# A change to a kernel

A Trainium2 kernel in Tile. Each change is traced through the code before it is run; then its result is given, and at the end why.

## The inputs

From the reference program:

~~~python
D_MODEL = 1024
BATCH = 1
SEQ = 512
DEPTH = 2
DEC_BATCH = 8
DEC_SEQ = 16
PAST_LEN = 512
CHUNK = 64
D_MIX = D_MODEL
D_LRU = D_MIX // 4
LRU_HEADS = 4
LRU_BLOCK = D_LRU // LRU_HEADS
CONV_W = 4
LRU_C = 8.0
D_SSM = D_MIX // 4
SSM_GROUP = 16
SSM_GROUPS = D_SSM // SSM_GROUP
SSM_STATE = 64
HEAD_DIM = 64
N_Q_HEADS = (D_MIX // 2) // HEAD_DIM
N_KV_HEADS = 2
GQA_GROUP = N_Q_HEADS // N_KV_HEADS
D_ATT = N_Q_HEADS * HEAD_DIM
D_KV = N_KV_HEADS * HEAD_DIM
WINDOW = 128
BAND_PREV = WINDOW // CHUNK
ROPE_THETA = 10000.0
D_IN = 2 * D_LRU + D_SSM + D_ATT + 2 * D_KV
D_FF = 4 * D_MODEL
RMS_EPS = 1e-6
NEG_INF = -1e30
kernel_name = "hybrid_rglru_s5_swa_stream_step"
F32 = jnp.float32
~~~

The reference program's inputs, by name, type and shape:

~~~text
x_prompt: float32 [1, 512, 1024]
x_sample: float32 [8, 16, 1024]
cache_conv_a: float32 [2, 8, 3, 256]
state_lru: float32 [2, 8, 256]
state_ssm_re: float32 [2, 8, 16, 64]
state_ssm_im: float32 [2, 8, 16, 64]
cache_k: float32 [2, 8, 128, 2, 64]
cache_v: float32 [2, 8, 128, 2, 64]
norm1: float32 [2, 1024]
w_in: float32 [2, 1024, 1536]
conv_w: float32 [2, 4, 256]
conv_b: float32 [2, 256]
w_rg: float32 [2, 4, 64, 64]
b_rg: float32 [2, 256]
w_ig: float32 [2, 4, 64, 64]
b_ig: float32 [2, 256]
lru_lambda: float32 [2, 256]
ssm_a_re: float32 [2, 16, 64]
ssm_a_im: float32 [2, 16, 64]
ssm_b_re: float32 [2, 16, 64, 16]
ssm_b_im: float32 [2, 16, 64, 16]
ssm_c_re: float32 [2, 16, 16, 64]
ssm_c_im: float32 [2, 16, 16, 64]
ssm_d: float32 [2, 256]
ssm_log_dt: float32 [2, 16]
w_glu: float32 [2, 256, 256]
b_glu: float32 [2, 256]
attn_sinks: float32 [2, 8]
w_out: float32 [2, 1024, 1024]
norm2: float32 [2, 1024]
w_up: float32 [2, 1024, 4096]
w_down: float32 [2, 4096, 1024]
norm_f: float32 [1024]
~~~

## The kernel

This version passes the check below. Parts that the changes do not touch are left out, as marked.

~~~python
import math
from contextlib import ExitStack
import numpy as np
import concourse.bass as bass
import concourse.tile as tile
from concourse import mybir
from concourse._compat import with_exitstack
from concourse.masks import make_identity
F32 = mybir.dt.float32
F32R = mybir.dt.float32r
I32 = mybir.dt.int32
AF = mybir.ActivationFunctionType
OP = mybir.AluOpType
AX = mybir.AxisListType
DM = 1024
NG = 320
DEPTH = 2
PAST = 512
_INS = [
    "x_prompt", "x_sample", "cache_conv_a", "state_lru", "state_ssm_re", "state_ssm_im", "cache_k", "cache_v",
    "norm1", "w_in", "conv_w", "conv_b", "w_rg", "b_rg", "w_ig", "b_ig", "lru_lambda",
    "ssm_a_re", "ssm_a_im", "ssm_b_re", "ssm_b_im", "ssm_c_re", "ssm_c_im", "ssm_d", "ssm_log_dt",
    "w_glu", "b_glu", "attn_sinks", "w_out", "norm2", "w_up", "w_down", "norm_f",
]
_OUTS = [
    ("yT", (2, 128, 8, 320)), ("coll", (2, 128, 2, 36)), ("send", (2, 128, 144)),
    ("kp", (2, 128, 128)), ("vp", (2, 128, 128)), ("ks", (2, 2, 128, 64)), ("vs", (2, 2, 128, 64)),
]
def _rope_tables():
# ... lines 30 to 32 left out
    for g in range(2):
        pos[g, :256] = 256 * g + np.arange(256)
        pos[g, 256:] = PAST + np.tile(np.arange(16), 4)
# ... lines 36 to 41 left out
def _cols(a):
    a = np.asarray(a)
    return a.reshape(-1, 128).T
_SM = ["norm1", "norm2", "conv_w", "conv_b", "b_rg", "b_ig", "lru_lambda", "ssm_d", "b_glu", "norm_f"]
def _layout(inputs):
    I = {n: np.asarray(inputs[n]) for n in _INS}
    A = {}
# ... lines 49 to 51 left out
    def tiles(w):
        return w.reshape(8, 128, -1, 128).transpose(2, 1, 0, 3)
# ... lines 54 to 56 left out
    orow = np.concatenate([np.arange(512), 512 + qcol - 768])
    A["w_in"] = np.stack([tiles(I["w_in"][l][:, ccol]) for l in range(DEPTH)])
    A["w_out"] = np.stack([tiles(I["w_out"][l][orow]) for l in range(DEPTH)])
    A["w_up"] = np.stack([tiles(I["w_up"][l]) for l in range(DEPTH)])
    A["w_down"] = np.stack([np.stack([tiles(I["w_down"][l][1024 * c:1024 * c + 1024]) for c in range(4)]) for l in range(DEPTH)])
    sm = [_cols(I[n]) for n in _SM]
    dup = lambda v: np.concatenate([v, v], 0)
    sm.append(dup(I["ssm_a_re"].reshape(32, 64).T))
    sm.append(dup(I["ssm_a_im"].reshape(32, 64).T))
    sm.append(np.broadcast_to(I["ssm_log_dt"].reshape(1, 32), (128, 32)))
    cc = np.concatenate([I["cache_conv_a"].reshape(48, 256), I["state_lru"].reshape(16, 256)], 0)
    sm.append(cc.reshape(64, 2, 128).transpose(2, 1, 0).reshape(128, 128))
    sk = I["attn_sinks"].reshape(2, 4, 2)
    sm.append(np.repeat(sk.transpose(2, 0, 1).reshape(2, 8), 64, 0))
    sm.append(np.repeat(I["attn_sinks"].T, 16, 0))
    st = np.concatenate([I["state_ssm_re"], I["state_ssm_im"]], -1)
    sm.append(st.transpose(3, 0, 1, 2).reshape(128, 256))
    A["sm"] = np.concatenate(sm, 1)
    br, bi = (I[n].transpose(0, 2, 1, 3).reshape(2, 64, 256) for n in ("ssm_b_re", "ssm_b_im"))
    cr, ci = (I[n].transpose(0, 3, 1, 2).reshape(2, 64, 256) for n in ("ssm_c_re", "ssm_c_im"))
    st = lambda u, v: np.concatenate([u, v], 1)
    A["bc"] = np.stack([st(br, bi), st(bi, br), st(cr, ci), st(ci, cr)], 2)
    gate = np.zeros((DEPTH, 128, 2, 2, 128), np.float32)
# ... lines 80 to 89 left out
def _returned(R):
# ... lines 91 to 95 left out
    conv_s, conv_p = coll[:, 9:33].reshape(2, 8, 3, 256), coll[:, 33:36].reshape(2, 1, 3, 256)
    send = R["send"].transpose(0, 2, 1)
    ss, sp = send[:, 0:128].reshape(2, 8, 16, 128), send[:, 128:144].reshape(2, 1, 16, 128)
    k_p = R["kp"].transpose(0, 2, 1).reshape(2, 1, 128, 2, 64)
    v_p = R["vp"].reshape(2, 1, 128, 2, 64)
# ... lines 101 to 105 left out
    def __init__(self, t):
        self.t = t
    def at(self, off, *shape, parts=128):
        n = 1
        for s in shape:
            n *= s
        v = self.t[0:parts, off:off + n]
        if len(shape) == 2:
            v = v.rearrange("p (a b) -> p a b", b=shape[1])
        elif len(shape) == 3:
            v = v.rearrange("p (a b c) -> p a b c", b=shape[1], c=shape[2])
        elif len(shape) == 4:
            v = v.rearrange("p (a b c d) -> p a b c d", b=shape[1], c=shape[2], d=shape[3])
        return v
@with_exitstack
def encoder_kernel(ctx: ExitStack, tc: tile.TileContext, a, o):
    nc = tc.nc
    PE, V, S, G = nc.tensor, nc.vector, nc.scalar, nc.gpsimd
    mm = PE.matmul
    tt = V.tensor_tensor
    act = S.activation
    def gcopy(out, in_):
        return G.tensor_scalar(out, in_, 1.0, 0.0, OP.mult, OP.add)
    def pool(name, bufs, **kw):
        return ctx.enter_context(tc.tile_pool(name=name, bufs=bufs, **kw))
# ... lines 131 to 136 left out
    def bank(tag):
        return pm.tile([128, 512], F32, tag=tag, name=tag, bufs=banks[tag])
    def bank3(tag, b, c):
        return bank(tag)[:, 0:b * c].rearrange("p (b c) -> p b c", c=c)
    def transpose(out, in_):
        n = in_.shape[0]
        PE.transpose(out, in_, ident[0:n, 0:n])
    def bigr():
        return big.tile([128, 8, 2, NG], F32R, tag="big", name="bigr")
    def bigf():
        return big.tile([128, 5192], F32, tag="big", name="bigf")
    ident = cst.tile([128, 128], F32, name="ident")
    make_identity(nc, ident)
    ones = cst.tile([128, 1], F32, name="ones")
    G.memset(ones, 1.0 / DM)
    act(cst.tile([128, 1], F32, name="early"), ones, AF.Exp)
    sgn = cst.tile([128, 1], F32, name="sgn")
    G.memset(sgn[0:64], -1.0)
    G.memset(sgn[64:128], 1.0)
    msg = cst.tile([128, 1], F32, name="msg")
    G.memset(msg[0:64], 1.0)
    G.memset(msg[64:128], -1.0)
    xT = cst.tile([128, 2, 8, NG], F32, name="xT")
    sm = cst.tile([128, a["sm"].shape[1]], F32, name="sm")
# ... lines 161 to 171 left out
    nskp = cst.tile([128, 2, 4], F32, name="nskp")
    nsks = cst.tile([128, 2], F32, name="nsks")
    hcols = cst.tile([128, 12], F32, name="hcols")
    l2sp = cst.tile([128, 2, 4], F32, name="l2sp")
    Mm = cst.tile([128, 8, 4, 16], F32, name="Mm")
    G.memset(Mm, 0.0)
    tab = cst.tile([128, 3840], F32, name="tab")
    setup = [bigf(), 0]
    def stile(parts, *shape):
        n = 1
        for v in shape:
            n *= v
        v = Carve(setup[0]).at(setup[1], *shape, parts=parts)
        setup[1] += n
        return v
    def dma(out, in_):
        return nc.sync.dma_start(out, in_)
    def wload(src, n):
        raw = wp.tile([128, 4, 128], F32, tag="raw", name="raw", bufs=4)
        dma(raw, src[:, 4 * n:4 * n + 4])
        return raw
    def wunit(src, raws=None):
        out = []
        for n in range(2):
            raw = raws[n] if raws else wload(src, n)
            h = wp.tile([128, 4, 128], F32R, tag="wh", name="wh")
            l = wp.tile([128, 4, 128], F32R, tag="wl", name="wl", bufs=4)
            act(h, raw, AF.Copy)
            tt(l, raw, h.bitcast(F32), OP.subtract)
            out.append((h, l))
        return out
    def wfull(src, raws=None):
        if raws:
            return raws
        l = wp.tile([128, 4, 128], F32R, tag="wl", name="wl", bufs=4).bitcast(F32)
        h = wload(src, 0)
        dma(l, src[:, 4:8])
        return h, l
    class Unit:
        def __init__(self, src, prods, norm=None, full=False, raws=None):
            self.src, self.prods, self.norm, self.full, self.raws = src, prods, norm, full, raws
            self.w = self.mid = None
        def load(self):
            if self.w is None:
                self.w = wfull(self.src, self.raws) if self.full else wunit(self.src, self.raws)
        def half(self, pt, m, n):
            for k in range(4 * n, 4 * n + 4):
                if self.full:
                    mm(pt, lhsT=self.w[n][:, k % 4], rhs=m[:, k], start=k == 0, stop=k == 7)
                else:
                    h, l = self.w[n]
                    mm(pt, lhsT=h[:, k % 4], rhs=m[:, k, 0], start=k == 0, stop=False)
                    mm(pt, lhsT=h[:, k % 4], rhs=m[:, k, 1], start=False, stop=False)
                    mm(pt, lhsT=l[:, k % 4], rhs=m[:, k, 0], start=False, stop=k == 7)
    def stream(items):
        items = list(items)
        units = [i for i in items if isinstance(i, Unit)]
        wait, late = [], []
        def clear(all_=False):
            for f in late:
                f()
            late.clear()
            while wait and (wait[0][0].norm is None or wait[0][0].norm.r is not None):
                unit, evac, pt = wait.pop(0)
                more = evac(pt)
                if more is not None:
                    late.append(more)
        for it in items:
            if not isinstance(it, Unit):
                it()
                continue
            it.load()
            n = units.index(it) + 1
            if n < len(units):
                units[n].load()
            for m, evac in it.prods:
                m = m() if callable(m) else m
                pt = bank("mm")[:, 0:NG]
                for half in range(2):
                    it.half(pt, m, half)
                    if half == 0:
                        if it.mid:
                            it.mid()
                            it.mid = None
                        clear()
                    yield
                wait.append((it, evac, pt))
            it.w = None
        clear()
        clear()
        assert not wait
    def run(*gens):
        for g in gens:
            for _ in g:
                pass
    def chain(*gens):
        for g in gens:
            yield from g
    def later(f):
        yield from f()
    def weave(steps, weights, fill, m):
        done, w, total = 0, 0, sum(weights)
        for v in weights:
            next(steps, None)
            w += v
            while done < int(w * m / total + 1e-6):
                next(fill, None)
                done += 1
    def turns(fill, m):
        for _ in range(m):
            next(fill, None)
    class Norm:
        def __init__(self, g, gain, full=False):
            self.g, self.gain, self.full = g, gain, full
            if full:
                c = Carve(bigf())
                self.h, self.sq = c.at(0, 8, NG), c.at(8 * NG, 8, NG)
            else:
                self.h = bigr() if gain is not None else None
            self.ss = tp.tile([128, NG], F32, tag="ss", name="ss", bufs=1)
            self.todo, self.r = [], None
        def scaled(self, k):
            x = xT[:, self.g, k]
            if self.full:
                V.tensor_scalar(self.h[:, k], x, self.gain(k), None, OP.mult)
            elif self.gain is not None:
                c = self.gain(k)
                act(self.h[:, k, 0], x, AF.Copy, scale=c)
                V.scalar_tensor_tensor(self.h[:, k, 1], x, c, self.h[:, k, 0].bitcast(F32), OP.mult, OP.subtract)
        def square(self, k):
            x = xT[:, self.g, k]
            if self.full and self.g == 0:
                act(self.sq[:, k], x, AF.Square)
                if k == 0:
                    V.tensor_scalar(self.sq[:, 0], self.sq[:, 0], 1e-6 * DM / 128, None, OP.add)
                self.todo.append((self.sq[:, k], k == 0, k == 7))
            elif k == 0:
                act(self.ss, x, AF.Square)
            else:
                sq = tp.tile([128, NG], F32, tag="sq", name="sq", bufs=1)
                tail = self.gain is None and k > 5
                if tail:
                    tt(sq, x, x, OP.mult)
                else:
                    act(sq, x, AF.Square)
                if k == 7 and tail:
                    self.todo.append((sq, False, True))
                elif k == 7 or tail:
                    V.scalar_tensor_tensor(self.ss, self.ss, 1e-6 * DM / 128, sq, OP.add, OP.add)
                    self.todo.append((self.ss, True, not tail))
                else:
                    G.tensor_tensor(self.ss, self.ss, sq, OP.add)
        def sums(self, v, start, stop):
            if start:
                self.bank = bank("fin")
            for i, t0 in enumerate((0, 128, 192)):
                mm(self.bank[:, 320 + i:321 + i], lhsT=v[:, t0:t0 + 128], rhs=ones, start=start and i == 0, stop=stop and i == 2)
        def flush(self):
            for t in self.todo:
                self.sums(*t)
            self.todo = []
        def add(self, k):
            self.scaled(k)
            self.square(k)
        def rsqrt(self):
            x = self.bank[:, 320:323]
            w = tp.tile([128, 2, 3], F32, tag="rsq", name="rsq", bufs=2)
            wi = tp.tile([128, 3], I32, tag="rsqi", name="rsqi", bufs=2)
# ... lines 340 to 350 left out
        def finish(self):
            with tc.high_priority():
                self.r = self.broadcast(self.rsqrt())
        def broadcast(self, y):
            b = self.bank[:, 0:NG]
            for i, (t0, p0) in enumerate(((0, 0), (128, 0), (256, 64))):
                n = 128 - p0
                mm(b[:, t0:t0 + n], lhsT=y[p0:128, i:i + 1].to_broadcast([n, 128]), rhs=ident[p0:128, p0:128], start=True, stop=True)
            r = tp.tile([128, NG], F32, tag="r", name="r", bufs=2)
            act(r, b, AF.Copy, scale=0.375)
            return r
    def small_prep():
        for n, name in enumerate(("b_rg", "b_ig", "b_glu")):
            V.tensor_scalar(hcols[:, 4 * n:4 * n + 4], cols[:, W[name]:W[name] + 4], 0.5, None, OP.mult)
        V.tensor_scalar(nskp, skp, -1.0, None, OP.mult)
        V.tensor_scalar(nsks, sks, -1.0, None, OP.mult)
# ... lines 367 to 382 left out
    def lru_const():
        lam = cols[:, W["lru_lambda"]:W["lru_lambda"] + 4]
        w = stile(128, 4, 4)
        z, z2, p, mx = (w[:, i] for i in range(4))
        both = stile(128, 2, 36)
        ab, y = both[:, 0, 0:4], both[:, 1, 0:4]
        V.tensor_scalar(mx, lam, -1.0, 0.0, OP.mult, OP.max)
        V.scalar_tensor_tensor(ab, lam, -1.0, lam, OP.mult, OP.min)
        V.tensor_copy(both[:, 0, 4:36], cT[:, 64:96])
        exp_small(both[:, 1], both[:, 0], 36)
        V.tensor_scalar(z, y, 2.0, None, OP.add)
        V.reciprocal(z, z)
        tt(z, z, y, OP.mult)
        tt(z2, z, z, OP.mult)
        V.tensor_scalar(p, z2, 1.0 / 15, 1.0 / 13, OP.mult, OP.add)
        for c in (1.0 / 11, 1.0 / 9, 1.0 / 7, 1.0 / 5, 1.0 / 3, 1.0):
            tt(p, p, z2, OP.mult)
            V.tensor_scalar(p, p, c, None, OP.add)
        tt(p, p, z, OP.mult)
        V.scalar_tensor_tensor(p, p, 2.0, mx, OP.mult, OP.add)
        V.tensor_scalar(l2sp[:, 0], p, -4.0, None, OP.mult)
        V.tensor_scalar(l2sp[:, 1], p, 2.0, None, OP.mult)
        return both[:, 1, 4:36]
    s5s = cst.tile([128, 9, 32], F32, name="s5s")
    AR, AIS, C4, S4, RHO, A4R, A4I, FR, FIS = (s5s[:, i] for i in range(9))
    def s5_small(dt):
        lr, li = cT[:, 0:32], cT[:, 32:64]
        w = stile(128, 13, 32)
        x, mag, th, k, r, ar, c1, sn, ai, den, t1, t2, nr = (w[:, i] for i in range(13))
        tt(x, lr, dt, OP.mult)
        exp_small(mag, x, 32)
        tt(th, li, dt, OP.mult)
        V.tensor_scalar(k, th, 0.15915494309189535, 12582912.0, OP.mult, OP.add)
        V.tensor_scalar(k, k, 12582912.0, None, OP.subtract)
        V.scalar_tensor_tensor(r, k, -6.28125, th, OP.mult, OP.add)
        V.scalar_tensor_tensor(r, k, -1.93500518798828125e-3, r, OP.mult, OP.add)
        V.scalar_tensor_tensor(r, k, -3.0199159819e-7, r, OP.mult, OP.add)
        V.tensor_scalar(r, r, -3.1415925, 3.1415925, OP.max, OP.min)
        act(sn, r, AF.Sin)
        act(ar, r, AF.Abs)
        V.tensor_scalar(ar, ar, -1.0, 1.57079632679, OP.mult, OP.add)
        act(c1, ar, AF.Sin)
        tt(AR, mag, c1, OP.mult)
        tt(ai, mag, sn, OP.mult)
        V.tensor_scalar(AIS, ai, sgn, None, OP.mult)
        tt(den, lr, lr, OP.mult)
        tt(t1, li, li, OP.mult)
        tt(den, den, t1, OP.add)
        V.reciprocal(den, den)
        V.tensor_scalar(nr, AR, -1.0, None, OP.add)
        tt(t1, nr, lr, OP.mult)
        tt(t2, ai, li, OP.mult)
        tt(t1, t1, t2, OP.add)
        tt(FR, t1, den, OP.mult)
        tt(t1, ai, lr, OP.mult)
        tt(t2, nr, li, OP.mult)
        tt(t1, t1, t2, OP.subtract)
        tt(t1, t1, den, OP.mult)
        V.tensor_scalar(FIS, t1, sgn, None, OP.mult)
        for _ in range(2):
            tt(t1, sn, c1, OP.mult)
            tt(t2, sn, sn, OP.mult)
            V.tensor_scalar(c1, t2, -2.0, 1.0, OP.mult, OP.add)
            V.tensor_scalar(sn, t1, 2.0, None, OP.mult)
        V.tensor_copy(C4, c1)
        V.scalar_tensor_tensor(S4, sn, -1.0, sgn.to_broadcast([128, 32]), OP.mult, OP.mult)
        tt(t1, mag, mag, OP.mult)
        tt(RHO, t1, t1, OP.mult)
        tt(A4R, RHO, C4, OP.mult)
        V.scalar_tensor_tensor(A4I, RHO, -1.0, S4, OP.mult, OP.mult)
    def cmul(eng, out, jout, wr, wis, z, jz, tmp, conj=False):
        A, B = (OP.subtract, OP.add) if conj else (OP.add, OP.subtract)
        eng.tensor_tensor(tmp, wis, jz, OP.mult)
        eng.tensor_tensor(out, wr, z, OP.mult)
        eng.tensor_tensor(out, out, tmp, A)
        if jout is not None:
            eng.tensor_tensor(tmp, wis, z, OP.mult)
            eng.tensor_tensor(jout, wr, jz, OP.mult)
            eng.tensor_tensor(jout, jout, tmp, B)
    def s5_const(L, K):
# ... lines 463 to 465 left out
        K["B"] = cst.tile([128, 8, 128], F32, name="Bm")
        K["C"] = cst.tile([128, 16, 4, 16], F32, name="Cm")
        K["M"] = Mm
        lay = lambda t: t[:, 16 * L:16 * L + 16]
        ar, ais, fr, fis = (lay(t).unsqueeze(2).to_broadcast([128, 16, 16]) for t in (AR, AIS, FR, FIS))
        pk = lambda t: t.rearrange("p (k r) c -> p k r c", r=2)
        bst, jb, r0, r1, tm = (c.at(256 * i, 16, 16) for i in range(5))
        Rp = c.at(1280, 8, 2, 4, 16)
        slot = lambda s: Rp[:, :, :, s]
        w4 = lambda t: pk(t)
        dma(c.at(0, 512), a["bc"][L, :, 0:2].rearrange("p a b -> p (a b)"))
        dma(c.at(3072, 512), a["bc"][L, :, 2:4].rearrange("p a b -> p (a b)"))
# ... lines 478 to 482 left out
        for q in range(2):
            b = bank3("sm", 4, 128)
            for i in range(4):
                transpose(b[:, i], Rp[:, 4 * q + i].rearrange("p r s c -> p (r s c)"))
            act(K["B"][:, 4 * q:4 * q + 4], b, AF.Copy)
        v0, v1, tm = (c.at(2304 + 256 * i, 16, 16) for i in range(3))
        cc, jc = (c.at(3072 + 256 * i, 16, 16) for i in range(2))
# ... lines 490 to 496 left out
        M = K["M"]
# ... lines 498 to 502 left out
        for p in (0, 64):
            act(M[p:p + 64, :, 3], b[p:p + 64, :, p // 64], AF.Copy)
            for t in range(3):
                dma(M[p:p + 16 * t + 16, :, t], M[p + 48 - 16 * t:p + 64, :, 3])
# ... lines 507 to 509 left out
        G.memset(s1[:, :, 0:1], 0.0)
        gcopy(cos[:, :, 1], lay(C4))
        gcopy(s1[:, :, 1], lay(S4))
        n = 2
        while n < 64:
# ... lines 515 to 524 left out
            t1, t2 = tmp[:, :, 0:m], tmp[:, :, 32:32 + m]
            cb, sb = cm_.to_broadcast([128, 16, m]), sm_.to_broadcast([128, 16, m])
            c0, s0 = cos[:, :, 1:n], s1[:, :, 1:n]
            c1, sd = cos[:, :, n + 1:2 * n], s1[:, :, n + 1:2 * n]
# ... lines 529 to 535 left out
        for t in (cos, s1):
            V.tensor_copy(t[:, :, 64:80].rearrange("p g (b n) -> p g b n", n=4),
                          t[:, :, 0:4].unsqueeze(2).to_broadcast([128, 16, 4, 4]))
        V.tensor_copy(rho, lay(RHO).unsqueeze(2).to_broadcast([128, 16, 80]))
        G.memset(rho[:, :, 0:1], 0.0)
        G.memset(rho[:, :, 64:80:4], 0.0)
    def layer_small(L, P):
        gg = cst.tile([128, 1024], F32, tag="gg", name="gg")
        dma(gg, a["gg"][L])
        P["bd"] = [gg[:, 256 * n:256 * n + 256].rearrange("p (t c) -> p t c", t=2) for n in range(2)]
        P["wglu"] = gg[:, 512:1024].rearrange("p (k c) -> p k c", k=2)
        P["s0"] = s0v[:, L]
        P["coll"] = cst.tile([128, 2, 36], F32, tag="coll", name="coll")
        P["send"] = cst.tile([128, 144], F32, tag="send", name="send")
        P["S5"] = {}
        yield from s5_const(L, P["S5"])
    def gelu2(eng, out, x):
        w = tp.tile([128, NG], F32, tag="gw", name="gw", bufs=1)
        act(w, x, AF.Square, scale=math.sqrt(0.044715))
        eng.scalar_tensor_tensor(w, w, 1.0, x, OP.add, OP.mult)
        act(w, w, AF.Tanh, scale=0.7978845608028654)
        V.scalar_tensor_tensor(out, w, 1.0, x, OP.add, OP.mult)
    class Proj:
        pass
    def in_alloc(q, *names):
        sh = {"uap": (2, 336), "ub": (2, NG), "q": (4, 256), "qS": (4, 4, 16), "ga": (2, NG), "kS": (64,), "vS": (64,)}
        for n in names:
            if not hasattr(q, n):
                setattr(q, n, tp.tile([128, *sh[n]], F32, tag=n, name=n, bufs=2 if n in ("ub", "q", "qS") else 1))
    def in_evac(L, P, g, q, kind, i, pt):
        r = q.r
        in_alloc(q, *{"ua": ("uap",), "k": ("kS",), "v": ("vS",), "q": ("q", "qS")}.get(kind, (kind,)))
        early = q.early[kind] if kind in q.early else 0
        if kind == "ub" and i < early:
            act(q.ub[:, i], pt, AF.Copy)
            G.tensor_tensor(q.ub[:, i], q.ub[:, i], r, OP.mult)
        elif kind == "ua" and i < early:
            u = q.uap[:, i]
            v = u[:, 259:335].rearrange("p (b t) -> p b t", t=19)[:, :, 3:19]
            act(u[:, 3:259], pt[:, 0:256], AF.Copy)
            act(v, pt[:, 256:320].rearrange("p (b t) -> p b t", t=16), AF.Copy)
            G.tensor_tensor(u[:, 3:259], u[:, 3:259], r[:, 0:256], OP.mult)
            G.tensor_tensor(v, v, r[:, 256:320].rearrange("p (b t) -> p b t", t=16), OP.mult)
        elif kind == "ua":
            u = q.uap[:, i]
            tt(u[:, 3:259], pt[:, 0:256], r[:, 0:256], OP.mult)
            tt(u[:, 259:335].rearrange("p (b t) -> p b t", t=19)[:, :, 3:19],
               pt[:, 256:320].rearrange("p (b t) -> p b t", t=16), r[:, 256:320].rearrange("p (b t) -> p b t", t=16), OP.mult)
        elif kind == "ub":
            tt(q.ub[:, i], pt, r, OP.mult)
        elif kind == "ga":
            t = tp.tile([128, NG], F32, tag="t", name="t", bufs=2)
            tt(t, pt, r, OP.mult)
            gelu2(V, q.ga[:, i], t)
        elif kind == "v":
            vT = tp.tile([128, NG], F32, tag="t", name="t", bufs=2)
            tt(vT, pt, r, OP.mult)
            gcopy(q.vS, vT[:, 256:320])
            def turn():
                b = bank3("sm", 2, 128)
                for j in range(2):
                    transpose(b[:, j], vT[:, 128 * j:128 * j + 128])
                act(kvs[L]["vt"][:, 2 * g:2 * g + 2], b, AF.Copy)
            return turn
        else:
            sw = tp.tile([128, NG], F32, tag="sw", name="sw", bufs=2)
            for p in range(0, 128, 64):
                act(sw[p:p + 32], pt[p + 32:p + 64], AF.Copy)
                act(sw[p + 32:p + 64], pt[p:p + 32], AF.Copy)
            G.tensor_tensor(sw, sw, q.sinr, OP.mult)
            if kind == "q":
                t = tp.tile([128, NG], F32, tag="t", name="t", bufs=2)
                tt(t, pt, q.cosr, OP.mult)
                tt(q.q[:, i], t[:, 0:256], sw[:, 0:256], OP.add)
                v4 = lambda z: z[:, 256:320].rearrange("p (b t) -> p b t", t=16)
                tt(q.qS[:, :, i], v4(t), v4(sw), OP.add)
            else:
                t = tp.tile([128, NG], F32, tag="t", name="t", bufs=2)
                tt(t, pt, q.cosr, OP.mult)
                tt(kvs[L]["kT"][:, 256 * g:256 * g + 256], t[:, 0:256], sw[:, 0:256], OP.add)
                tt(q.kS, t[:, 256:320], sw[:, 256:320], OP.add)
    kvs = {}
    def in_proj(L, g, norm, q, raws=None):
        w_in = a["w_in"][L]
        units = [("ua", 0), ("ua", 1), ("ub", 0), ("ub", 1), ("k", 0), ("v", 0)]
        units += [("q", i) for i in range(4)] + [("ga", 0), ("ga", 1)]
        order = (4, 5, 6, 7, 8, 9, 0, 1, 2, 3, 10, 11) if L == 0 and g == 0 else range(12)
        def begin():
            if g == 0:
                kvs[L] = {"kT": cst.tile([128, 512], F32, tag="kT", name="kT"), "vt": cst.tile([128, 4, 128], F32, tag="vt", name="vt")}
            q.early = {"ua": 2, "ub": 2} if L == 0 and g == 0 else {"ua": 2}
        def factors():
            norm.finish()
            q.r = norm.r
            cs = tp.tile([128, 2, NG], F32, tag="cs", name="cs", bufs=1)
            q.cosr, q.sinr = cs[:, 0], cs[:, 1]
            dma(cs, a["rope"][g])
            for t in (q.cosr, q.sinr):
                G.tensor_tensor(t, t, q.r, OP.mult)
        def evac(kind, i):
            def f(pt):
                with tc.high_priority():
                    return in_evac(L, None, g, q, kind, i, pt)
            return f
        items = [Unit(w_in[n], [(lambda: norm.h, evac(*units[n]))], norm, norm.full, raws if n == order[0] else None) for n in order]
        items[1].mid, items[2].mid = norm.flush, factors
        return [begin] + items
    def lru(L, P, g, q, mix, c):
        u = q.uap
        LP = 332
        us = u[:, :, 259:335].rearrange("p c (b t) -> p c b t", t=19)
        if g == 0:
            G.memset(u[:, :, 0:3], 0.0)
        else:
            gcopy(u[:, :, 0:3], P["coll"][:, :, 33:36])
        gcopy(us[:, :, :, 0:3], ccT[:, :, 24 * L + 12 * g:24 * L + 12 * g + 12].rearrange("p c (b t) -> p c b t", t=3))
        col = lambda name, n: cols[:, W[name] + n:W[name] + n + 1]
        x2, t2, i2 = (c.at(3200 + 2 * LP * n, 2, LP) for n in range(3))
        for ct in range(2):
            xc, t_, i_ = x2[:, ct], t2[:, ct], i2[:, ct]
            act(xc, u[:, ct, 0:LP], AF.Identity, scale=col("conv_w", 8 * L + ct), bias=col("conv_b", 2 * L + ct))
            for j in range(1, 4):
                V.scalar_tensor_tensor(xc, u[:, ct, j:j + LP], col("conv_w", 8 * L + 2 * j + ct), xc, OP.mult, OP.add)
            gcopy(P["coll"][:, ct, 9 + 12 * g:21 + 12 * g].rearrange("p (b t) -> p b t", t=3), us[:, ct, :, 16:19])
            gcopy(P["coll"][:, ct, 33:36], u[:, ct, 256:259])
        for ct in range(2):
            xc, t_, i_ = x2[:, ct], t2[:, ct], i2[:, ct]
            yield
            for n, dst in enumerate((t_, i_)):
                b = bank("sm")[:, 0:LP]
                mm(b, lhsT=P["bd"][n][:, ct], rhs=xc, start=True, stop=True)
                act(dst, b, AF.Tanh, scale=0.5, bias=hcols[:, 4 * n + 2 * L + ct:4 * n + 2 * L + ct + 1])
            V.scalar_tensor_tensor(i_, i_, 1.0, xc, OP.add, OP.mult)
            a_ = xc
            ns, sp = (l2sp[:, n, 2 * L + ct:2 * L + ct + 1] for n in range(2))
            act(a_, t_, AF.Exp, scale=ns, bias=ns)
            act(t_, t_, AF.Tanh, scale=sp, bias=sp)
        yield
        act(t2, t2, AF.Sqrt, scale=0.25)
        V.scalar_tensor_tensor(t2, x2, 1.0, t2, OP.add, OP.mult)
        tt(i2, i2, t2, OP.mult)
        G.memset(x2[:, :, 258:LP:19], 0.0)
        gcopy(i2[:, :, 258:LP:19], ccT[:, :, 48 + 8 * L + 4 * g:48 + 8 * L + 4 * g + 4])
        h = t2
        for ct in range(2):
            init = 0.0 if g == 0 else P["coll"][:, ct, 8:9]
            V.tensor_tensor_scan(h[:, ct], x2[:, ct], i2[:, ct], init, OP.mult, OP.add)
        gcopy(P["coll"][:, :, 8:9], h[:, :, 255:256])
        hs = h[:, :, 256:332].rearrange("p c (b t) -> p c b t", t=19)[:, :, :, 3:19]
        gcopy(P["coll"][:, :, 4 * g:4 * g + 4], hs[:, :, :, 15])
        ov = i2[:, :, 0:NG]
        G.tensor_tensor(ov[:, :, 0:256], h[:, :, 0:256], q.ga[:, :, 0:256], OP.mult)
        G.tensor_tensor(ov[:, :, 256:320].rearrange("p c (b t) -> p c b t", t=16), hs,
                        q.ga[:, :, 256:320].rearrange("p c (b t) -> p c b t", t=16), OP.mult)
        mix = mix()
        act(mix[:, 0:2, 0], ov, AF.Copy, scale=0.5)
        V.scalar_tensor_tensor(mix[:, 0:2, 1], ov, 0.5, mix[:, 0:2, 0].bitcast(F32), OP.mult, OP.subtract)
        if g == 1:
            dma(o["coll"][L], P["coll"])
    def s5(L, P, g, q, mix, c):
        K = P["S5"]
        u = q.ub
        D, J, Us, zz = c.at(0, 16, 80), c.at(1280, 16, 80), c.at(2560, 2, 4, 80), c.at(2560, 2, NG)
        f = lambda t: t.rearrange("p g n -> p (g n)")
        col = lambda name, n: cols[:, W[name] + n:W[name] + n + 1]
        bl, e, je = (tp.tile([128, 16, 5], F32, tag=n, name=n) for n in ("bl", "se", "sj"))
        cts = [(ct, slice(8 * ct, 8 * ct + 8)) for ct in range(2)]
        for ct, gs in cts:
# ... lines 704 to 707 left out
            for t in range(4):
                transpose(b[:, t], u[:, ct, t::4])
            act(u2.rearrange("p g t c -> p t g c"), b.rearrange("p t (g c) -> p t g c", c=16), AF.Copy)
        for ct, gs in cts:
            yield
# ... lines 713 to 717 left out
        for ct, gs in cts:
            yield
            d, jz = D[:, gs], J[:, gs]
            bs = [bank3("sm", 4, 80) for r in range(2)]
            for k in range(4):
                for r, p in enumerate((slice(0, 64), slice(64, 128))):
                    mm(bs[r][:, k], lhsT=K["B"][p, 4 * ct + k], rhs=Us[p, ct, k], start=True, stop=True)
            for r, b in enumerate(bs):
                ev = lambda t: t[:, r::2]
                act(ev(bl[:, gs]), b[:, :, 63:80:4], AF.Copy)
                sw = ev(jz)
                for h in range(2):
                    act(sw[64 * h:64 * h + 64], b[64 - 64 * h:128 - 64 * h], AF.Copy)
                tt(ev(d)[:, :, 1:80], b[:, :, 0:79], ev(K["cos"][:, gs])[:, :, 1:80], OP.mult)
        if g == 0:
            G.memset(D[:, :, 0:1], 0.0)
        else:
            gcopy(D[:, :, 0:1], P["send"][:, 128:144].unsqueeze(2))
        for ct, gs in cts:
            d, jz = D[:, gs], J[:, gs]
            cos, s1, rho = (K[n][:, gs] for n in ("cos", "s1", "rho"))
            G.tensor_tensor(jz[:, :, 0:79], jz[:, :, 0:79], s1[:, :, 1:80], OP.mult)
            G.tensor_tensor(d[:, :, 1:80], d[:, :, 1:80], jz[:, :, 0:79], OP.add)
            gcopy(d[:, :, 64:80:4].rearrange("p g b -> p b g"), P["s0"][:, 4 * g:4 * g + 4, gs])
            V.tensor_tensor_scan(f(d), f(rho), f(d), 0.0, OP.mult, OP.add)
            for h in range(2):
                act(jz[64 * h:64 * h + 64], d[64 - 64 * h:128 - 64 * h], AF.Copy)
            tt(d, d, cos, OP.mult)
            G.tensor_tensor(jz, jz, s1, OP.mult)
            tt(d, d, jz, OP.subtract)
        for ct, gs in cts:
            yield
            d = D[:, gs]
            y2 = c.at(1280 + 640 * ct, 4, 4, 32, parts=80)
            bs = [bank3("sm", 4, 64)[0:80] for r in range(2)]
            tc2 = lambda t: t.rearrange("p t c -> p (t c)")
            for k in range(4):
                for r, p in enumerate((slice(0, 64), slice(64, 128))):
                    mm(bs[r][:, k], lhsT=Us[p, ct, k], rhs=tc2(K["M"][p, 4 * ct + k]), start=k == 0, stop=False)
            for k in range(4):
                for r in range(2):
                    mm(bs[r][:, k], lhsT=d[:, 2 * k + r], rhs=tc2(K["C"][:, 8 * ct + 2 * k + r]), start=False, stop=k == 3)
            for r, b in enumerate(bs):
                act(y2[:, :, :, 16 * r:16 * r + 16], b.rearrange("p k (t c) -> p t k c", c=16), AF.Copy)
        for ct, gs in cts:
            y2 = c.at(1280 + 640 * ct, 4, 4, 32, parts=80)
            yield
            b = bank3("sm", 4, 80)
            for t in range(4):
                transpose(b[:, t], y2[:, t].rearrange("p k c -> p (k c)"))
            n4 = lambda t: t.rearrange("p (n t) -> p n t", t=4)
            V.scalar_tensor_tensor(n4(zz[:, ct]), n4(u[:, ct]), col("ssm_d", 2 * L + ct), b.rearrange("p t n -> p n t"), OP.mult, OP.add)
            gelu2(V, zz[:, ct], zz[:, ct])
        sl = D[:, :, 63:80:4]
        for h in range(2):
            act(je[64 * h:64 * h + 64], sl[64 - 64 * h:128 - 64 * h], AF.Copy)
        lay = lambda t: t[:, 16 * L:16 * L + 16].unsqueeze(2).to_broadcast([128, 16, 5])
        G.tensor_tensor(e, sl, lay(A4R), OP.mult)
        G.tensor_tensor(je, je, lay(A4I), OP.mult)
        G.tensor_tensor(e, e, je, OP.add)
        G.tensor_tensor(e, e, bl, OP.add)
        gcopy(P["send"][:, 128:144], e[:, :, 0])
        gcopy(P["send"][:, 64 * g:64 * g + 64].rearrange("p (b g) -> p g b", b=4), e[:, :, 1:5])
        sg = c.at(1280, 2, NG)
        yield
        for ct in range(2):
            b = bank("sm")[:, 0:NG]
            for k in range(2):
                mm(b, lhsT=P["wglu"][:, k, 128 * ct:128 * ct + 128], rhs=zz[:, k], start=k == 0, stop=k == 1)
            act(sg[:, ct], b, AF.Tanh, scale=0.25, bias=hcols[:, 8 + 2 * L + ct:9 + 2 * L + ct])
        V.scalar_tensor_tensor(sg, sg, 1.0, zz, OP.add, OP.mult)
        mix = mix()
        act(mix[:, 2:4, 0], sg, AF.Copy, scale=0.25)
        V.scalar_tensor_tensor(mix[:, 2:4, 1], sg, 0.25, mix[:, 2:4, 0].bitcast(F32), OP.mult, OP.subtract)
        if g == 1:
            dma(o["send"][L], P["send"])
    def attention(L, P, g, q, mix, c, cs, base):
        c, mix = c(), mix()
        kcT, p = c.at(0, 2, 2, 144), [c.at(640 + 288 * n, 2, 144) for n in range(2)]
        vc, pt = c.at(1280, 2, 2, 128), [c.at(640 + 288 * n, 2, 128) for n in range(2)]
        half = [slice(32 * n, 32 * n + 16) for n in range(2)]
        vn, pn = ([c.at(v, 2, 128)[h] for h in half] for v in (1792, 2048))
        sets = [[cs.at(base + 640 * n, 2, 320) for n in range(2)], [c.at(640 * n, 2, 320) for n in range(2)]]
        PTs = [c.at(1280 + 512 * n, 2, 256) for n in range(2)]
        kT, vt = kvs[L]["kT"], kvs[L]["vt"]
        def loads():
            for hf in range(2):
                dma(kcT[:, hf, :, 0:128], a["kc"][L, 2 * g + hf])
                dma(vc[:, hf], a["vc"][L, 2 * g + hf])
        def own():
            gcopy(kcT[:, :, :, 128:144], q.kS.rearrange("p (h b t) -> p h b t", t=16, h=2))
            b = bank3("sm", 4, 128)[0:16]
            for hf in range(2):
                for i in range(2):
                    transpose(b[:, 2 * hf + i], q.vS[:, 16 * (2 * hf + i):16 * (2 * hf + i) + 16])
            for hf in range(2):
                V.tensor_copy(vn[hf], b[:, 2 * hf:2 * hf + 2])
        def stores():
            dma(o["vs"][L, g], q.vS)
            dma(o["ks"][L, g], q.kS)
            if g == 1:
                dma(o["vp"][L], vt[:, 3])
                dma(o["kp"][L], kT[:, 384:512])
        def soft(b, x, sk, nsk, one):
            st4 = tp.tile([128, 5, 4], F32, tag="st4", name="st4", bufs=2)
            mx, nm, den, es, rd = (st4[:, n] for n in range(5))
            n2 = 2 * len(b)
            for m in range(len(b)):
                V.reduce_max(mx[:, 2 * m:2 * m + 2], b[m], axis=AX.X)
            if one:
                V.tensor_scalar(nm, mx, -0.125, nsk, OP.mult, OP.min)
            else:
                V.scalar_tensor_tensor(nm, mx, -0.125, nsk, OP.mult, OP.min)
            for n in range(n2):
                act(x[n // 2][:, n % 2], b[n // 2][:, n % 2], AF.Exp, scale=0.125, bias=nm[:, n:n + 1], accum_out=den[:, n:n + 1])
            if one:
                act(es, nm, AF.Exp, bias=sk)
            else:
                tt(es, sk, nm, OP.add)
                act(es, es, AF.Exp)
            tt(rd, den, es, OP.add)
            V.reciprocal(rd, rd)
            for n in range(n2):
                v = x[n // 2][:, n % 2]
                (G if n % 2 else V).tensor_scalar(v, v, rd[:, n:n + 1], None, OP.mult)
        def sprobs():
            bs = [bank3("sm", 2, 256) for hf in range(2)]
            for hf, b in enumerate(bs):
                for i in range(2):
                    for kv in range(2):
                        mm(b[64 * kv:64 * kv + 64, i, 0:144], lhsT=q.qS[64 * kv:64 * kv + 64, 2 * hf + i].rearrange("p i t -> p (i t)"),
                           rhs=kcT[64 * kv:64 * kv + 64, hf, i], start=True, stop=True)
            soft([b[:, :, 0:144] for b in bs], p, sks[:, L:L + 1], nsks[:, L:L + 1], True)
        def sturned(hf):
            b = bank3("sm", 4, 128)
            for n in range(2):
                transpose(b[:, n], p[hf][:, n, 0:128])
                transpose(b[0:16, 2 + n], p[hf][:, n, 128:144])
            act(pt[hf], b[:, 0:2], AF.Copy)
            V.tensor_copy(pn[hf], b[0:16, 2:4])
        def svalues(hf):
            b = bank3("sm", 2, 64)
            for n in range(2):
                for own_, (v, w) in enumerate(((vc[:, hf], pt[hf]), (vn[hf], pn[hf]))):
                    for kv in range(2):
                        ps = slice(64 * kv, 64 * kv + 64)
                        mm(b[ps, n], lhsT=v[:, n, ps], rhs=w[:, n, ps], start=own_ == 0, stop=own_ == 1)
            src = b.rearrange("p b (i q) -> p b i q", i=4)
            dst = mix[:, 4:8, :, 256 + 32 * hf:288 + 32 * hf].rearrange("p i h (b q) -> p b i h q", b=2)
            act(dst[:, :, :, 0], src, AF.Copy)
            tt(dst[:, :, :, 1], src, dst[:, :, :, 0].bitcast(F32), OP.subtract)
        def geo(cq):
            j, ch = 2 * g + cq // 2, cq % 2
            cc = 2 * j + ch
            nk = 64 * min(cc + 1, 3)
            return j, ((1,) if j == 0 else (0, 1)), nk, 64 * max(cc - 2, 0), 256 - nk, 64 - 64 * ch
# ... lines 874 to 888 left out
        def turned(cq, kv):
            j, kts, nk, k0, st, w0 = geo(cq)
            b = bank("sm").rearrange("p (t n q) -> p t n q", t=2, n=2)
            for kt in kts:
                for n in range(2):
                    transpose(b[:, kt, n], sets[cq % 2][kv][:, n, w0 + 128 * kt:w0 + 128 * kt + 128])
            t0 = kts[0]
            src = b[:, t0:2].rearrange("p t n q -> p t (n q)")
            if kv == 0:
                act(PTs[kv][:, t0:2], src, AF.Copy)
            else:
                V.tensor_copy(PTs[kv][:, t0:2], src)
        def values(cq):
            j, kts, nk, k0, st, w0 = geo(cq)
            b = bank("sm")[:, 0:256]
            for kv in range(2):
                for kt in kts:
                    mm(b[64 * kv:64 * kv + 64, :], lhsT=vt[:, j - 1 + kt, 64 * kv:64 * kv + 64], rhs=PTs[kv][:, kt],
                       start=kt == kts[0], stop=kt == 1)
            src = b.rearrange("p (i q) -> p i q", i=4)
            q0 = 64 * cq
            act(mix[:, 4:8, 0, q0:q0 + 64], src, AF.Copy)
            tt(mix[:, 4:8, 1, q0:q0 + 64], src, mix[:, 4:8, 0, q0:q0 + 64].bitcast(F32), OP.subtract)
        def turn(cq):
            for kv in range(2):
                turned(cq, kv)
        def urgent(f, *v):
            with tc.high_priority():
                f(*v)
        loads()
# ... lines 919 to 925 left out
        urgent(sturned, 0)
        yield
        urgent(sturned, 1)
        stores()
        yield
        urgent(svalues, 0)
        urgent(svalues, 1)
        yield
        urgent(probs, 1)
        yield
        for cq in range(4):
            urgent(turn, cq)
            yield
            if cq < 2:
                urgent(probs, cq + 2)
                yield
            urgent(values, cq)
            yield
    TURNS = {False: "A0 L3 S1 S1 L1 S1 S1 L1 S2 S6 A1 A1 L6 A2 A1 A1 A1 A1 S2 A1 A1 S2 A1 A1 S3 A1 A1 S3 A1 A1 S2 A1 A1".split(),
             True: "A1 A1 A1 A1 A1 A1 A1 A1 L4 A1 A1 L1 A1 S1 S1 L1 A1 A2 S1 S1 A1 A1 S2 S6 A1 L6 A1 A1 S2 S2 S2 S2 S2".split()}
    WEIGHTS = {k: [int(t[1:]) for t in v] for k, v in TURNS.items()}
    def mixers(L, P, g, q, out, scratch=None):
        c = Carve(bigf() if scratch is None else scratch)
        mix = []
        def gens(n):
            if not mix:
                mix.append(bigr())
            return mix[0]
        out["mix"] = gens
        ca = []
        def catt():
            if not ca:
                ca.append(Carve(tp.tile([128, 2304], F32, tag="att", name="att")))
            return ca[0]
        G3 = {"L": lru(L, P, g, q, lambda: gens(0), c), "S": s5(L, P, g, q, lambda: gens(0), c),
              "A": attention(L, P, g, q, lambda: gens(0), catt, c, 3200 if scratch is None else 1280)}
        for t in TURNS[scratch is not None]:
            next(G3[t[0]], None)
            yield
        for v in G3.values():
            assert next(v, "end") == "end"
    def out_tile(L, g, k, pt, norm):
        tt(xT[:, g, k], xT[:, g, k], pt, OP.add)
        if norm is not None:
            norm.add(k)
    def out_proj(L, g, mix, hm):
        def begin():
            hm[g] = Norm(g, lambda k: cols[:, W["norm2"] + 8 * L + k:W["norm2"] + 8 * L + k + 1])
        evac = lambda k: lambda pt: out_tile(L, g, k, pt, hm[g])
        return [begin] + [Unit(a["w_out"][L, k], [(lambda: mix["mix"](0), evac(k))]) for k in range(8)]
    mark = {}
    def up_evac(norm, am, f, pt):
        t = tp.tile([128, NG], F32, tag="t", name="t", bufs=2)
        V.scalar_tensor_tensor(t, pt, 0.0, norm.r, OP.max, OP.mult)
        act(t, t, AF.Square)
        mark["pool"] = gcopy(am[:, f, 0], t)
        mark["dve"] = tt(am[:, f, 1], t, am[:, f, 0].bitcast(F32), OP.subtract)
    def mlp(L, c, gs, hm, nxt=None, norms=None, fresh=()):
        am = {}
        def begin():
            for g in gs:
                am[g] = bigr()
        def up(g, f):
            return (lambda: hm[g].h, lambda pt: up_evac(hm[g], am[g], f, pt))
        def down(g, k):
            def evac(pt):
                if k == 0 and nxt:
                    norms[g] = nxt(g)
                out_tile(L, g, k, pt, norms[g] if nxt else None)
            return (lambda: am[g], evac)
        ups = [Unit(a["w_up"][L, 8 * c + f], [up(g, f) for g in gs], hm[gs[0]] if fresh and f < 3 else None) for f in range(8)]
        items = [begin] + ups + [Unit(a["w_down"][L, c, k], [down(g, k) for g in gs]) for k in range(8)]
        for g in fresh:
            ups[1].mid, ups[2].mid = (lambda g=g: hm[g].flush()), (lambda g=g: hm[g].finish())
        return items
    n1 = lambda L: (lambda k: cols[:, 8 * L + k:8 * L + k + 1])
    norms = {}
    def first(g):
        norms[g] = Norm(g, n1(0), full=True)
        raws = []
        for k in range(0, 8, 2):
            dma(xT[:, g, k:k + 2], a["x"][g, :, k:k + 2])
            if g == 0 and k < 4:
                raws.append(wload(a["w_in"][0, 4], k // 2))
        for k in range(8):
            norms[g].add(k)
        return raws
    def finals(g):
        for k in range(8):
            c = cols[:, W["norm_f"] + k:W["norm_f"] + k + 1]
            act(xT[:, g, k], xT[:, g, k], AF.Copy, scale=c)
        norms[g].finish()
        r = norms[g].r
        b = norms[g].bank[:, 0:NG]
        for k in range(8):
            if k % 3 == 2:
                G.tensor_tensor(xT[:, g, k], xT[:, g, k], r, OP.mult)
            else:
                V.scalar_tensor_tensor(xT[:, g, k], xT[:, g, k], 0.375, b, OP.mult, OP.mult)
            if k % 2:
                dma(o["yT"][g, :, k - 1:k + 1], xT[:, g, k - 1:k + 1])
    ctx.enter_context(tc.manual_schedule(engines={mybir.EngineType.PE}))
    warm = bank("fin")
    for _ in range(12):
        mm(warm[:, 0:128], lhsT=Mm[:, 0:2].rearrange("p a b c -> p (a b c)"), rhs=Mm[:, 0:2].rearrange("p a b c -> p (a b c)"), start=True, stop=True)
    dma(sm[:, 0:80], a["sm"][:, 0:80])
    raws = first(0)
    P = {}
    q, m = [Proj(), Proj()], [{}, {}]
    A = stream(in_proj(0, 0, norms[0], q[0], raws))
    turns(A, 2)
    dma(sm[:, 80:], a["sm"][:, 80:])
    small_prep()
    s5_small(lru_const())
    small = layer_small(0, P)
    next(small)
    first(1)
    turns(A, 10)
    M = mixers(0, P, 0, q[0], m[0], setup[0])
    tw = WEIGHTS[True]
    F = chain(A, stream(in_proj(0, 1, norms[1], q[1])))
    weave(M, tw[0:9], F, 9)
    run(small)
    weave(M, tw[9:], F, 19)
    tw = WEIGHTS[False]
    for L in range(DEPTH):
        last = L == DEPTH - 1
        if L:
            F = stream(in_proj(L, 1, norms[1], q[1]))
            turns(F, 10)
        M = mixers(L, P, 1, q[1], m[1])
        hm = {}
        F = chain(F, stream(out_proj(L, 0, m[0], hm)), later(lambda: stream(mlp(L, 0, (0,), hm, fresh=(0,)))))
        weave(M, tw, F, 58 if L else 52)
        run(M, F)
        run(stream(out_proj(L, 1, m[1], hm)))
        run(stream(mlp(L, 0, (1,), hm, fresh=(1,))))
        F = stream(mlp(L, 1, (0, 1), hm))
        turns(F, 16)
        if not last:
            P = {}
            small = layer_small(L + 1, P)
            with tc.issue_after(mark["pool"].ins), tc.issue_after(mark["dve"].ins):
                next(small)
        run(F)
        F = stream(mlp(L, 2, (0, 1), hm))
        if not last:
            weave(small, [1, 1], F, 40)
        run(F)
        nxt = (lambda g: Norm(g, None)) if last else (lambda g: Norm(g, n1(L + 1)))
        norms = {}
        F = stream(mlp(L, 3, (0,), hm, nxt, norms))
        if last:
            run(F)
            items = mlp(L, 3, (1,), hm, nxt, norms)
            items[2].mid, items[4].mid = norms[0].flush, lambda: finals(0)
            run(stream(items))
        else:
            run(F)
            q, m = [Proj(), Proj()], [{}, {}]
            F = stream(in_proj(L + 1, 0, norms[0], q[0]))
            turns(F, 10)
            M = mixers(L + 1, P, 0, q[0], m[0])
            F = chain(F, stream(mlp(L, 3, (1,), hm, nxt, norms)))
            weave(M, tw, F, 46)
            run(M, F)
    norms[1].flush()
    finals(1)
def _build(arrays):
    import concourse.bacc as bacc
    nc = bacc.Bacc("TRN2", target_bir_lowering=False, num_devices=1)
    a, o = {}, {}
    for name, v in arrays.items():
        a[name] = nc.dram_tensor(name, v.shape, mybir.dt.from_np(v.dtype), kind="ExternalInput").ap()
    for name, shape in _OUTS:
        o[name] = nc.dram_tensor(name, shape, F32, kind="ExternalOutput").ap()
    with tile.TileContext(nc, schedule_with_timeline_sim=True) as tc:
        encoder_kernel(tc, a, o)
    return nc
def kernel(**inputs):
    from concourse.bass_utils import run_bass_kernel_spmd as _run
    arrays = _layout(inputs)
    nc = _build(arrays)
    r = _run(nc, [arrays], core_ids=[0])
    return _returned(r.results[0])
~~~

## The check

Each version is built for the chip and then run in the instruction-level simulator with its race detector on. The run must end, and the outputs must be finite and agree with the reference within bounds. A version can fail by a data race, a semaphore race, a deadlock, NaN or inf, wrong values, a read of memory that it has not written, or a refusal by the build. The simulator fills memory that was never written with NaN and refuses most reads of bytes that still belong to an earlier tile. Tile gives a tile its slot at its first write; tiles of one tag take their slots in the order in which the code first writes them, while other ready work may be reordered; a deadlock over slots is found when the kernel is built.

## Change 1, to the kernel above

~~~diff
--- before.py
+++ after.py
@@ -611,15 +611,15 @@
                 tt(q.qS[:, :, i], v4(t), v4(sw), OP.add)
             else:
                 t = tp.tile([128, NG], F32, tag="t", name="t", bufs=2)
-                tt(t, pt, q.cosr, OP.mult)
+                mark["k"] = tt(t, pt, q.cosr, OP.mult)
                 tt(kvs[L]["kT"][:, 256 * g:256 * g + 256], t[:, 0:256], sw[:, 0:256], OP.add)
                 tt(q.kS, t[:, 256:320], sw[:, 256:320], OP.add)
-    kvs = {}
+    kvs, mark = {}, {}
     def in_proj(L, g, norm, q, raws=None):
         w_in = a["w_in"][L]
         units = [("ua", 0), ("ua", 1), ("ub", 0), ("ub", 1), ("k", 0), ("v", 0)]
         units += [("q", i) for i in range(4)] + [("ga", 0), ("ga", 1)]
-        order = (4, 5, 6, 7, 8, 9, 0, 1, 2, 3, 10, 11) if L == 0 and g == 0 else range(12)
+        order = (5, 0, 1, 4, 6, 7, 8, 9, 2, 3, 10, 11) if L == 0 and g == 0 else range(12)
         def begin():
             if g == 0:
                 kvs[L] = {"kT": cst.tile([128, 512], F32, tag="kT", name="kT"), "vt": cst.tile([128, 4, 128], F32, tag="vt", name="vt")}
@@ -630,8 +630,9 @@
             cs = tp.tile([128, 2, NG], F32, tag="cs", name="cs", bufs=1)
             q.cosr, q.sinr = cs[:, 0], cs[:, 1]
             dma(cs, a["rope"][g])
-            for t in (q.cosr, q.sinr):
-                G.tensor_tensor(t, t, q.r, OP.mult)
+            with tc.high_priority():
+                for t in (q.cosr, q.sinr):
+                    G.tensor_tensor(t, t, q.r, OP.mult)
         def evac(kind, i):
             def f(pt):
                 with tc.high_priority():
@@ -768,16 +769,6 @@
             n4 = lambda t: t.rearrange("p (n t) -> p n t", t=4)
             V.scalar_tensor_tensor(n4(zz[:, ct]), n4(u[:, ct]), col("ssm_d", 2 * L + ct), b.rearrange("p t n -> p n t"), OP.mult, OP.add)
             gelu2(V, zz[:, ct], zz[:, ct])
-        sl = D[:, :, 63:80:4]
-        for h in range(2):
-            act(je[64 * h:64 * h + 64], sl[64 - 64 * h:128 - 64 * h], AF.Copy)
-        lay = lambda t: t[:, 16 * L:16 * L + 16].unsqueeze(2).to_broadcast([128, 16, 5])
-        G.tensor_tensor(e, sl, lay(A4R), OP.mult)
-        G.tensor_tensor(je, je, lay(A4I), OP.mult)
-        G.tensor_tensor(e, e, je, OP.add)
-        G.tensor_tensor(e, e, bl, OP.add)
-        gcopy(P["send"][:, 128:144], e[:, :, 0])
-        gcopy(P["send"][:, 64 * g:64 * g + 64].rearrange("p (b g) -> p g b", b=4), e[:, :, 1:5])
         sg = c.at(1280, 2, NG)
         yield
         for ct in range(2):
@@ -789,6 +780,16 @@
         mix = mix()
         act(mix[:, 2:4, 0], sg, AF.Copy, scale=0.25)
         V.scalar_tensor_tensor(mix[:, 2:4, 1], sg, 0.25, mix[:, 2:4, 0].bitcast(F32), OP.mult, OP.subtract)
+        sl = D[:, :, 63:80:4]
+        for h in range(2):
+            act(je[64 * h:64 * h + 64], sl[64 - 64 * h:128 - 64 * h], AF.Copy)
+        lay = lambda t: t[:, 16 * L:16 * L + 16].unsqueeze(2).to_broadcast([128, 16, 5])
+        G.tensor_tensor(e, sl, lay(A4R), OP.mult)
+        G.tensor_tensor(je, je, lay(A4I), OP.mult)
+        G.tensor_tensor(e, e, je, OP.add)
+        G.tensor_tensor(e, e, bl, OP.add)
+        gcopy(P["send"][:, 128:144], e[:, :, 0])
+        gcopy(P["send"][:, 64 * g:64 * g + 64].rearrange("p (b g) -> p g b", b=4), e[:, :, 1:5])
         if g == 1:
             dma(o["send"][L], P["send"])
     def attention(L, P, g, q, mix, c, cs, base):
@@ -973,7 +974,6 @@
             hm[g] = Norm(g, lambda k: cols[:, W["norm2"] + 8 * L + k:W["norm2"] + 8 * L + k + 1])
         evac = lambda k: lambda pt: out_tile(L, g, k, pt, hm[g])
         return [begin] + [Unit(a["w_out"][L, k], [(lambda: mix["mix"](0), evac(k))]) for k in range(8)]
-    mark = {}
     def up_evac(norm, am, f, pt):
         t = tp.tile([128, NG], F32, tag="t", name="t", bufs=2)
         V.scalar_tensor_tensor(t, pt, 0.0, norm.r, OP.max, OP.mult)
@@ -1006,7 +1006,7 @@
         for k in range(0, 8, 2):
             dma(xT[:, g, k:k + 2], a["x"][g, :, k:k + 2])
             if g == 0 and k < 4:
-                raws.append(wload(a["w_in"][0, 4], k // 2))
+                raws.append(wload(a["w_in"][0, 5], k // 2))
         for k in range(8):
             norms[g].add(k)
         return raws
@@ -1038,9 +1038,11 @@
     small_prep()
     s5_small(lru_const())
     small = layer_small(0, P)
-    next(small)
+    turns(A, 8)
+    with tc.issue_after(mark["k"].ins):
+        next(small)
     first(1)
-    turns(A, 10)
+    turns(A, 6)
     M = mixers(0, P, 0, q[0], m[0], setup[0])
     tw = WEIGHTS[True]
     F = chain(A, stream(in_proj(0, 1, norms[1], q[1])))
~~~

### Trace

1. Hunks in order.
- `in_evac`: the k branch stores its first `tt` as `mark["k"]`.
- `kvs, mark = {}, {}` replaces the later `mark = {}`.
- `order` for layer 0, group 0 becomes 5, 0, 1, 4, 6, 7, 8, 9, 2, 3, 10, 11.
- `factors`: the two GpSimd multiplies on `cs` gain high priority.
- `s5`: the block reading `D[:, :, 63:80:4]` and `bl`, writing `je`, `e` and `P["send"]`, moves past the last yield, the gate matmuls and the `mix` writes.
- `first`: the preload becomes `w_in[0, 5]`.
- Main: `turns(A, 8)`, then `next(small)` under `issue_after`, `first(1)`, `turns(A, 6)`. That is 16 turns where there were 12.

2. Is `mark["k"]` set when `mark["k"].ins` is read? `stream` yields twice per unit.
- Turns 1-2: unit 5. Turns 3-4: unit 0, with `norm.flush` as `items[1].mid`.
- Turn 5: unit 1's first half, then `factors`, so `norm.r` is set. `clear` evacuates v and ua 0.
- Turn 7: unit 4's first half. `clear` runs the v transposes from `late`, then evacuates ua 1.
- Turn 9: unit 6 begins, unit 4 is in `wait`, and `clear` evacuates k.

Turns 2 + 8 = 10 reach past turn 9, so the key exists. The value is a `tt` result, the kind that `mark["dve"].ins` already uses. `in_evac` reads `mark` as a closure name bound before any call, and `up_evac` finds the same dictionary.

3. Do the preloaded weights match? `raws if n == order[0]` gives them to n = 5, and `wload(a["w_in"][0, 5], k // 2)` loads that tile. `wfull` returns the two raws in the order of halves 0 and 1. Matched.

4. Does the new order read something not yet made? At turn 5 `mid()` precedes `clear()`, so `q.r`, `q.cosr` and `q.sinr` exist before any evacuation. `kvs[0]` and `q.early` come from `begin`. The v branch takes one `t` buffer and its transposes are traced at turn 7, before the k branch takes the next. The PE order is the traced one; the transposes need `vT`, which needs `r` from the broadcast matmuls of turn 5. All dependencies point backwards. `wait` still holds at most the same number of `mm` banks, since `factors` is still the third unit's mid.

5. Can the high priority reorder the `cs` multiplies wrongly? They read `cs` after `dma(cs, ...)` and read `q.r`; both are tracked tile accesses. Priority picks among ready work only, and the later readers `q.cosr` and `q.sinr` remain tracked.

6. Can `issue_after` close a cycle? It puts Vector instructions of `next(small)` behind k's `tt`. They are traced after it, and k's `tt` depends on `pt`, `cosr` and a `t` slot, all traced earlier. The edge is forward. The first writes in tag `big` keep their relative order too: `setup`, `norms[0]`, whatever `s5_const` carves (line left out), then `norms[1]`.

7. Does group 0's mixer find its projections? After 16 turns, unit 8 has been evacuated and unit 9 awaits turn 17. In the old order, after 12 turns, unit 9 (index 5) awaited turn 13. The relative position for attention is identical. The first weave gives 9 fills, reaching turn 25; A's 25th `next` runs its closing clears, so ub and ga are complete before the first S token. uap was evacuated at turns 5 and 7, before L4.

8. Does group 1, now four turns further on, hit single-buffered tiles too early? Its first turn is A-turn 25, the last fill after L4.
- `uap` (one buffer): written from its turn 5, in the second weave. All reads of group 0's `uap` are before `lru`'s first yield, traced at L4.
- `kS`, `vS`: evacuated at its turns 11 and 13. Group 0's last reads are in `stores()`. Fourteen yields are printed from `sturned` on and there are 18 A tokens, so `stores` falls at about the fifth or sixth, within the first eight.
- `cs`: rewritten at its turn 5; group 0's readers end by turn 17.
- `ga`: evacuated at its turns 23 and 25, while this weave ends at its turn 20, with L6 already traced.

Each reuse follows the trace of the earlier readers, so the slot waits point backwards.

9. Does the four-turn lead overfill `big` in the layer-0 weave with m = 52? The remaining fill is now 4 + 16 + 32 = 52 turns, formerly 56. Weights sum to 53, so fills track weight closely.
- Old: `norms[1].h` ends near fill 8, `hm[0]` first written near 11, `mix1` at L6 near 19, `mix0` ends near 24, `am` near 29.
- New: 4, 7, 19, 20, 25.

The first-write order (c, `hm[0]`, `mix1`, `am`) is the same, and the peak is still four live tiles. If F runs dry, `next(fill, None)` returns quietly and `run(M, F)` finishes M.

10. Does the moved S5 block still see its data? `D` is words 0-1279 of the carve. After the old position come `sg` at 1280-1919, reads of `zz` at 2560, and `mix` in another tile. `lru` starts at 3200; attention's `sets` use 3200 upward or 1280-2559. Nothing printed overwrites 0-1279. `je`, `e` and `bl` are their own tiles. The scratch tile was already alive across the `mix` writes, since `sg` feeds them, so its slot is held no differently in kind.

11. Does the block run at all for layer 0, group 0, where nothing runs M to its end after the weave? The gate code beside it, writing `mix[:, 2:4]`, sits after the same last yield, and `out_proj` reads those columns. There are 11 S tokens; nine yields are printed, and lines 704 to 707 are left out. If the gate tail is reached by the eleventh `next`, the moved block follows it with no yield between. The passing version's correct outputs require that the tail is reached, so the moved block is reached as well.

12. Is `send` ordered? Group 0 writes `P["send"][:, 128:144]` in that tail, traced before group 1's `gcopy(D[:, :, 0:1], P["send"]...)`. In group 1 the block still precedes `dma(o["send"][L], P["send"])`, and the carried-in columns are read before being rewritten. Operands are unchanged; GpSimd touches only SBUF, in keeping with the Trainium skill's PSUM page, which bars it from PSUM.

13. Weighing. No printed line gives a missing writer, a backward edge or an overlapping write. The riskiest new access is the late read of `D[:, :, 63:80:4]`, closed by `sg = c.at(1280, 2, NG)` lying above `D`. The residual risk is slot pressure from `next(small)` in unseen lines. The forecast is a pass.

Verdict before the run: it passes the check (chance of passing: 88 in 100).

### Result

The version passed the check. It also gave the right result on a Trainium2 chip.

## Why change 1 passed

A near version read memory that it had not written, or went out of bounds:

~~~text
RuntimeError: Attempt to read data for sbuf tensor qS_468 (id: 63) accessed memory that's partially uninitialized
~~~

From that version to this one:

~~~diff
--- before.py
+++ after.py
@@ -1043,5 +1043,5 @@
         next(small)
     first(1)
-    turns(A, 2)
+    turns(A, 6)
     M = mixers(0, P, 0, q[0], m[0], setup[0])
     tw = WEIGHTS[True]
~~~

The weakest place is attention's `sprobs`, traced among the attention tokens of the first weave, while few fills have been handed out. `sprobs` takes `q.qS[64 * kv:64 * kv + 64, 2 * hf + i]`, which spans all four q units, while `in_evac` writes one unit at a time through `q.qS[:, :, i]`.

The new `order` puts q units 6 to 9 at positions 4 to 7, so they are evacuated at turns 11, 13, 15 and 17; the old order gave 7, 9, 11 and 13. Two more units come first, which costs four turns. `turns(A, 6)` pays for them: 2 + 8 + 6 = 16 turns, so the last unit lands on the weave's first fill, traced after token 2, exactly as with 12 turns in the old order.

With `turns(A, 2)` only 12 turns precede the weave. Turn 17 is then the fifth fill, due when `int(w * 9 / 12)` reaches 5, after token 7. The message names `qS` as "partially uninitialized". The reader is likely the `sprobs` matmul; its call stands in left-out lines, but the printed yields put it before token 7.

The deciding rule is Tile's: it orders a read only behind writes traced before it. The message fits it. The chip result is reported for this version; no chip run of the near version is shown.

The trace in hindsight. Step 7 decided it: "unit 9 awaits turn 17" after 16 turns, against turn 13 after 12, recounts correctly. It did not quote the `qS` read in `sprobs`, which is why that count matters, and step 13 ranked the late `D` read as riskiest instead. Step 6 is wrong in its list of first writes in tag `big`: by the printed lines `first(0)` writes `norms[0].h` before `lru_const` makes the first printed write through `stile`, so `norms[0]` comes before `setup`. Both versions share that order, so its conclusion stands. Steps 6, 8, 9 and 11 lean on left-out lines: the carve in `s5_const`, attention's first yields, the number of `big` buffers, and the yields in `s5`. The pass settles their doubts about slots and about the S5 tail being reached.

To carry over. When work units in a software-interleaved stream are reordered, recount the turn at which each unit's result is written, and check that the turns run beforehand still put the last needed write ahead of its first reader in trace order.
